# A change to a kernel

A Trainium2 kernel in raw Bass. Each change is traced through the code before it is run; then its result is given, and at the end why.

## The inputs

From the reference program:

~~~python
D_MODEL = 1024
BATCH = 1
SEQ = 512
DEPTH = 1
GRID_W = 64
CTX_LEN = 256
NA_HEADS = 8
NA_HEAD_DIM = 64
NA_WIDTH = NA_HEADS * NA_HEAD_DIM
NA_KH = 8
NA_KW = 16
NA_QB_W = 16
NA_KB_W = NA_QB_W + NA_KW
NA_NCB = GRID_W // NA_QB_W
HG_HEADS = 4
HG_DK = 128
HG_WIDTH = HG_HEADS * HG_DK
HG_CHUNK = 64
MIX_WIDTH = NA_WIDTH + HG_WIDTH
IN_COLS = 3 * NA_WIDTH + 5 * HG_WIDTH
PEER_HEADS = 8
PEER_NKEYS = 128
PEER_EXPERTS = PEER_NKEYS * PEER_NKEYS
PEER_TOPK = 16
PEER_DQ = 256
PEER_BLOCK = 128
N_MOD = 6
EPS = 1e-6
SB_HEADS = 8
SB_HEAD_DIM = 64
SB_WIDTH = SB_HEADS * SB_HEAD_DIM
MLA_HEADS = 8
MLA_NOPE_DIM = 64
MLA_ROPE_DIM = 32
MLA_V_DIM = 64
MLA_Q_RANK = 384
MLA_KV_RANK = 256
MLA_WIDTH = MLA_HEADS * MLA_V_DIM
MLA_QK_DIM = MLA_NOPE_DIM + MLA_ROPE_DIM
Q_BLOCK = 128
ROPE_BASE = 10000.0
SPLITS = (SB_WIDTH, SB_WIDTH, SB_WIDTH, SB_WIDTH,
          MLA_Q_RANK, MLA_KV_RANK, MLA_ROPE_DIM, MLA_WIDTH,
          D_MODEL, D_MODEL)
IN_WIDTH = int(sum(SPLITS))
def setup_inputs(seed=0):
    out = dict(first_inputs(seed))
    for name, value in second_inputs(seed + 1).items():
        if name != "x":
            out[name + "_2"] = value
    return out
def setup_inputs(seed=0):
    import zlib
    import numpy as np
    out = dict(_drawn_inputs(seed))
    spreads = {}
    factors = {'ctx': 2.833,
     'b_mod': 5.407,
     'norm1': 5.118,
     'norm2': 3.796,
     'na_rpb': 8.0,
     'hg_lb': 5.201,
     'hg_norm': 6.613,
     'b_ada_2': 8.0,
     'norm_gain_2': 8.0,
     'q_norm_gain_2': 8.0,
     'w_uq_2': 6.682,
     'kv_norm_gain_2': 8.0,
     'w_ukv_2': 3.224,
     'w_branch_b_2': 3.332,
     'final_norm_gain_2': 2.773}
    for name, (base, spread) in spreads.items():
        noise = np.random.default_rng([zlib.crc32(name.encode()), seed]).standard_normal(out[name].shape)
        drawn = base * np.exp(spread * noise) if base else spread * noise
        out[name] = jnp.asarray(drawn.astype(out[name].dtype))
    for name, factor in factors.items():
        out[name] = (out[name] * factor).astype(out[name].dtype)
    return out
~~~

## The kernel

This version passes the check below. Parts that the changes do not touch are left out, as marked.

~~~python
from contextlib import ExitStack
import numpy as np
import concourse.bass as bass
from concourse import mybir
F32 = mybir.dt.float32
F32R = mybir.dt.float32r
U32 = mybir.dt.uint32
BF16 = mybir.dt.bfloat16
I32 = mybir.dt.int32
ALU = mybir.AluOpType
ACT = mybir.ActivationFunctionType
AX = mybir.AxisListType
P = 128
D = 1024
T = 512
C = 256
# ... lines 17 to 20 left out
HG = 4
# ... lines 22 to 24 left out
NKEYS, TOPK, PH = 128, 16, 8
# ... lines 26 to 31 left out
_COLS = [("c", 8), ("c_ctx", 8), ("c_2", 8), ("b_mod", 48), ("norm1", 8), ("norm2", 8), ("norm_f", 8),
         ("b_ada_2", 24), ("norm_gain_2", 8), ("q_norm_gain_2", 3), ("kv_norm_gain_2", 2),
         ("final_norm_gain_2", 8), ("hg_norm", 4), ("hg_lb", 16)]
# ... lines 35 to 40 left out
def col(k, name, a=0, b=None):
    start, count = COL[name]
    return k.cols[:, start + a:start + (count if b is None else b)]
# ... lines 44 to 64 left out
    def link(ins):
        k.links += 1
        ins.then_inc(k.linked, 1)
        eng.wait_ge(k.linked, k.links)
    return link
def phase_project(k):
    nc, ps = k.nc, k.ps
    with ExitStack() as ctx:
# ... lines 73 to 87 left out
        ctxT = tiles(flat(k.mixT)[:, 0:2048], C)
        spare = tiles(flat(k.mixT)[:, 0:2048], PIECE1)
        c_row, sig = flat(k.mixT)[:, 2048:3072], tiles(flat(k.mixT)[:, 3072:4096], 512)
        row_gate = flat(k.mixT)[:, 3072:4096]
        c_row_2 = flat(k.hgate)[:, 0:1024]
        late_w, vnat = tiles(flat(k.xT)[:, 0:2048], D), tiles(flat(k.xT)[:, 2048:4096], 512)
        sufc = flat(k.xT)[:, 2048:4096].rearrange("p (d h t) -> p d h t", d=2, h=HG)
        pred_f = flat(k.xT)[:, 0:14 * P]
        rx, rc = k.ic[:, 0, :], k.ic[:, 1, 0:C]
        squares = [tiles(flat(k.kT)[:, 0:2048], T), tiles(flat(k.raws)[:, 0:2048], T), tiles(flat(k.kT)[:, 0:2048], C)]
        mod_rows = flat(k.hgate)
        mod_w = [[k.vw[:]], [tiles(k.u_first[:], CHUNK), k.hq[:]], [k.fx[0][:], k.fx[1][:]], [k.ix[:], k.qT[:]]]
# ... lines 100 to 117 left out
        dests = {"in0": lambda n: k.qT[:, n, :], "in1": lambda n: k.kT[:, n, 0:T], "in3": lambda n: k.hq[:, n, :],
                 "in4": lambda n: k.fx[0][:, n, :], "in5": lambda n: k.fx[1][:, n, :], "in7": lambda n: k.hgate[:, n, :]}
# ... lines 120 to 223 left out
        def _(dve):
            link = chain(dve, k)
            dve.wait_ge(load_cols, 16)
            lb0, lb1 = col(k, "hg_lb", 0, 8), col(k, "hg_lb", 8, 16)
# ... lines 228 to 231 left out
            dve.tensor_tensor(sc[:, :, 0], col(k, "c"), sgc[:, 0:8], ALU.mult).then_inc(silu_c, 1)
            dve.tensor_tensor(sc[:, :, 1], col(k, "c_ctx"), sgc[:, 8:16], ALU.mult).then_inc(silu_c, 1)
            dve.wait_ge(lb_exp, 1)
            link(dve.tensor_tensor(lbt[:, 2, :], lbt[:, 0, :], lbt[:, 1, :], ALU.add))
            link(dve.reciprocal(lbt[:, 3, :], lbt[:, 2, :]))
            link(dve.tensor_tensor(lbt[:, 0, :], lbt[:, 0, :], lbt[:, 3, :], ALU.mult))
            link(dve.tensor_scalar(lbt[:, 1, :], lbt[:, 0, :], -1.0, 1.0, ALU.mult, ALU.add))
            for h in range(2):
                dve.wait_ge(squared, h + 1)
                dve.tensor_reduce((rx, row_gate[:, 0:T])[h], squares[h].rearrange("p k t -> p t k"), AX.X, ALU.add).then_inc(gathered, 1)
            dve.wait_ge(squared, 3)
            dve.tensor_reduce(rc, squares[2].rearrange("p k t -> p t k"), AX.X, ALU.add).then_inc(gathered, 1)
# ... lines 244 to 246 left out
            link(dve.reciprocal(rx, rx))
# ... lines 248 to 252 left out
            link(dve.reciprocal(rc, rc))
# ... lines 254 to 256 left out
            b16 = col(k, "b_mod", 0, 16).unsqueeze(2).to_broadcast([P, 16, 2])
            link(dve.tensor_tensor(m1[:], ps[:, 7, 0:32].rearrange("p (j s) -> p j s", s=2), b16, ALU.add))
            g8 = col(k, "norm1").unsqueeze(2).to_broadcast([P, 8, 2])
# ... lines 260 to 285 left out
            def forget_gates(d):
                dve.wait_ge(evac, done_by[at[f"in{4 + d}"] + 3])
                for h in range(HG):
# ... lines 289 to 293 left out
            def context_scan(d):
# ... lines 295 to 299 left out
                for h in range(HG):
# ... lines 301 to 312 left out
            for p in range(NP):
# ... lines 314 to 320 left out
                if p == NP - 2:
# ... lines 322 to 324 left out
                    dve.tensor_tensor(k.mod[:, 16:48], late[:, 0:LATE_MODS], col(k, "b_mod", 16, 48), ALU.add)
                    dve.tensor_tensor(k.ada[:], late[:, LATE_MODS:LATE], col(k, "b_ada_2"), ALU.add)
# ... lines 327 to 336 left out
        def _(act):
# ... lines 338 to 344 left out
            for h in range(2):
                act.wait_ge(load_x[h], 16)
                act.activation(squares[h], k.xT[:, 4 * h:4 * h + 4, :], ACT.Square).then_inc(squared, 1)
            act.wait_ge(load_c, 16)
            act.wait_ge(gathered, 1)
            act.activation(squares[2], ctxT, ACT.Square).then_inc(squared, 1)
# ... lines 351 to 457 left out
def recurrent_steps():
    steps = [("ctx", d, 0) for d in range(2)]
    for unit in range(HG):
# ... lines 461 to 464 left out
def phase_mix(k):
    nc, ps = k.nc, k.ps
# ... lines 467 to 472 left out
    HP = 2
# ... lines 474 to 478 left out
    with ExitStack() as ctx:
# ... lines 480 to 485 left out
        state = sb("ctx_state", [P, 2, HG, P])
        suf = sb("suf", [P, HP, T])
        A = sb("A_diag", [P, HP * TILES, P])
        pred, toep, mask = k.pred, k.toep, k.mask
        first = k.raws[:].rearrange("p r c -> p (r c)")
        aoff = first[:, 0:12 * P].rearrange("p (h i t) -> p h i t", h=HP, i=6)
        pT = first[:, 12 * P:12 * P + 2 * T].rearrange("p (i t) -> p i t", i=2)
        kk, qd, kd = sb("kk", [P, HP, T]), sb("qd", [P, 2, HP, T]), sb("kd", [P, 2, HP, T])
# ... lines 494 to 496 left out
        exped, recip, normed = k.sem("na_exp"), k.sem("na_recip"), k.sem("na_normed")
# ... lines 498 to 503 left out
        av, squares, norm_mm = k.sem("av_done"), k.sem("hg_squares"), k.sem("hg_norm_mm")
        rooted, rin, hg_out = k.sem("hg_rooted"), k.sem("hg_root_in"), k.sem("hg_out")
# ... lines 506 to 515 left out
        def heads(unit):
            return slice(HP * (unit // 2), HP * (unit // 2) + HP)
# ... lines 518 to 520 left out
        def totals(pre, s, d):
# ... lines 522 to 524 left out
            return [x[:, :, at:at + 1].to_broadcast([P, HP * T // (2 * m), m]) for x in (a, b)]
# ... lines 526 to 534 left out
        def _(pool):
            for unit in range(HG):
# ... lines 537 to 565 left out
        def _(pe):
# ... lines 567 to 577 left out
            def turn(i):
                pe.wait_ge(normed, i + 1)
# ... lines 580 to 584 left out
            def values(i):
                h, c = items[i]
                pair = i // 2
                pe.wait_ge(turned_sb, i + 1)
                if i % 2 == 0 and pair:
                    pe.wait_ge(stored, pair)
# ... lines 591 to 596 left out
            def context(d):
                if d:
                    pe.wait_ge(turned_c_sb, 1)
                for i in range(2 * HG):
# ... lines 601 to 605 left out
                for h in range(HG):
# ... lines 607 to 610 left out
            def level(unit, s):
                d, H = unit % 2, HP * (unit // 2)
                if s == 0:
# ... lines 614 to 616 left out
                    elif unit % 2 == 0:
                        pe.wait_ge(rin, HP * (unit // 2))
                    q, key, x = k.hq, kk, H
# ... lines 620 to 623 left out
                if s <= LEV:
                    for h in range(HP):
# ... lines 626 to 633 left out
                elif s == 8:
                    pe.wait_ge(level_cp, n_cp(unit, LEV, 0))
                    for h in range(HP):
# ... lines 637 to 641 left out
                else:
                    pe.wait_ge(level_cp, n_cp(unit, LEV, 1))
                    pe.wait_ge(off_cp, 2 * unit + 1)
                    for h in range(HP):
# ... lines 646 to 650 left out
            def read_out(unit):
                d, H = unit % 2, HP * (unit // 2)
# ... lines 653 to 657 left out
                elif d == 0:
                    pe.wait_ge(hg_out, HP * (unit // 2))
                for h in range(HP):
# ... lines 661 to 673 left out
                    last.then_inc(av, 1)
            def norms(pair):
                for h in range(HP):
                    pe.wait_ge(squares, HP * pair + h + 1)
                    pe.matmul(ps[:, 4 + h, :], k.ones[:], k.mixT[:, 4 + HP * pair + h, :], start=True,
# ... lines 679 to 696 left out
        def _(act):
            def copies(unit, s):
# ... lines 699 to 701 left out
                if s == 8:
                    if unit:
                        act.wait_ge(av, HP * unit)
# ... lines 705 to 709 left out
            def squared(pair):
                for h in range(HP):
                    act.wait_ge(av, 2 * HP * pair + HP + h + 1)
                    act.activation(k.mixT[:, 4 + HP * pair + h, :], ps[:, 6 + h, :], ACT.Square).then_inc(squares, 1)
            def roots(pair):
                for h in range(HP):
                    act.wait_ge(rin, HP * pair + h + 1)
                    root = k.hq[:, HP * pair + h, :]
                    act.activation(root, root, ACT.Sqrt).then_inc(rooted, 1)
            for n in range(SLOTS_N):
# ... lines 720 to 723 left out
                if 0 <= n - 1 < N:
                    act.wait_ge(recip, n)
                    act.activation(s_sb[:, (n - 1) % 3, :], s_sb[:, (n - 1) % 3, :], ACT.Copy,
                                   scale=sums[:, n - 1, 1:2]).then_inc(normed, 1)
# ... lines 728 to 750 left out
                if 0 <= n - 3 < N and (n - 3) % 2:
                    pair = (n - 3) // 2
                    hp, c = divmod(pair, NCB)
                    act.wait_ge(summed, 2 * pair + 2)
                    act.activation(k.mixT[:, hp, :].rearrange("p (r c l) -> p c r l", r=ROWS, c=NCB)[:, c],
                                   ps[:, 3, 0:P].rearrange("p (r l) -> p r l", r=ROWS),
                                   ACT.Copy).then_inc(stored, 1)
        @block.vector
        def _(dve):
            link = chain(dve, k)
            def item(n):
                h, c = items[n]
                dve.wait_ge(table, variant[c] + 1)
                dve.wait_ge(scored, n + 1)
                if n >= 3:
                    dve.wait_ge(turned, n - 2)
                dve.tensor_tensor_reduce(
                    s_sb[:, n % 3, 0:WIN].rearrange("p (r x) -> p r x", r=ROWS),
                    ps[:, n % 2, 0:WIN].rearrange("p (r x) -> p r x", r=ROWS), bias[:, variant[c], :, h, :],
                    1.0, LOWEST, ALU.add, ALU.max, mx[:, n, 0:1]).then_inc(maxed, 1)
                dve.tensor_tensor_reduce(s_sb[:, n % 3, WIN:512], ps[:, n % 2, WIN:512], k.zeros[:, 0:C], 1.0, LOWEST,
                                         ALU.add, ALU.max, mx[:, n, 1:2]).then_inc(maxed, 1)
                dve.wait_ge(maxed, 2 * n + 2)
                dve.tensor_reduce(mx[:, n, 2:3], mx[:, n, 0:2], AX.X, ALU.max, negate=True).then_inc(nmax, 1)
            def inverse(i):
                dve.wait_ge(exped, i + 1)
                dve.reciprocal(sums[:, i, 1:2], sums[:, i, 0:1]).then_inc(recip, 1)
            def copied(unit, s):
                d = unit % 2
                for h in range(HP):
                    dve.wait_ge(level_mm, n_mm(unit, s, h))
                    src = ps[:, 4 + h, :].rearrange("p (i t) -> p i t", t=P)
                    dst = A[:, TILES * h:TILES * (h + 1), :]
                    if s == 0:
                        if unit and h == 0:
                            dve.wait_ge(av, HP * unit)
                        ins = dve.tensor_tensor(dst, src, k.ident[:].unsqueeze(1).to_broadcast([P, TILES, P]), ALU.mult)
                    else:
                        dve.wait_ge(level_cp, n_cp(unit, s - 1, h))
                        ins = dve.copy_predicated(
                            dst, pred[:, d, s - 1, :].unsqueeze(1).to_broadcast([P, TILES, P]), src)
                    ins.then_inc(level_cp, 1)
            def q_free(unit, s):
                m = 10 * unit + s - 1
                if m < 2:
                    return
                if s >= 3:
                    dve.wait_ge(level_mm, n_mm(unit, s - 2))
                elif s == 2:
                    dve.wait_ge(av, HP * unit)
                else:
                    dve.wait_ge(level_mm, n_mm(unit - 1, 9))
            def level(unit, s):
                d, H = unit % 2, heads(unit)
                pre = k.fx[d][:, H, :]
                if s == 0:
                    if unit:
                        dve.wait_ge(k_ready, n_k(unit - 1, 9))
                    dve.tensor_scalar(kk[:], pre, -1.0, 1.0, ALU.mult, ALU.add).then_inc(kk_ready, 1)
                    return
                q_free(unit, s)
                q = qd[:, (10 * unit + s - 1) % 2]
                if 10 * unit + s - 1 < 2:
                    if unit == 0 and s == 1:
                        dve.wait_ge(state_mm, 2)
                    dve.tensor_tensor(q, k.hq[:, H, :], pre, ALU.mult).then_inc(q_ready, 1)
                else:
                    dve.tensor_tensor(halves(q, s, d)[1], halves(k.hq[:, H, :], s, d)[1], halves(pre, s, d)[1],
                                      ALU.mult).then_inc(q_ready, 1)
                tot_s, tot_q = totals(pre, s, d)
                if s < 9:
                    dve.wait_ge(k_ready, n_k(unit, s))
                    side = halves(suf, s, d)[0]
                    dve.tensor_tensor(side, side, tot_q, ALU.mult).then_inc(suf_done, 1)
                    dve.wait_ge(suf_done, n_suf(unit, s))
                dve.wait_ge(q_ready, n_q(unit, s))
                side = halves(pre, s, d)[1]
                link(dve.tensor_tensor(side, side, tot_s, ALU.mult))
                if s - 1 <= LEV:
                    copied(unit, s - 1)
            def read_out(unit):
                q_free(unit, 10)
                dve.tensor_tensor(qd[:, (10 * unit + 9) % 2], k.hq[:, heads(unit), :], k.fx[unit % 2][:, heads(unit), :],
# ... lines 834 to 851 stand in the diff
                              toep[:, :, :, off:off + KB].rearrange("p a h m -> p (a h) m"),
                              mask[:, 0, :].unsqueeze(1).to_broadcast([P, ROWS * NH, KB]), ALU.add).then_inc(table, 1)
            for n in range(SLOTS_N):
# ... lines 855 to 860 stand in the diff
                    item(n)
                if 0 <= n - 1 < N:
                    inverse(n - 1)
# ... lines 864 to 869 stand in the diff
GW2 = EXPERT_TILES * P
UH = 4
UNITS = (T // P) * 2 * PH // UH
DENSE = T - P
SELF = T // P - 1
BATCH = 8
BATCHES = DENSE // BATCH
PER_BLOCK = TOKEN_BLOCK // BATCH
BLOCKS = DENSE // TOKEN_BLOCK
PICKS = PH * TOPK
RING = 5
PICK_AT = 16
TURN_AT = 43
SPREAD_AT = 44
def unit_step(u):
    return OUT_G + 2 + 2 * u if u < 4 else OUT_G + 10 + 9 * (u - 4) // 4
def pick_step(n):
    if n < 44:
        return PICK_AT + (SPREAD_AT - PICK_AT) * n // 44
    if n < 106:
        return SPREAD_AT + BATCHES // EXPERT_TILES * (n - 44) // 62
    return GROUPS - 8 + 8 * (n - 106) // 22
# ... lines 892 to 898 stand in the diff
    pe.matmul(out, wh, ml, start=False, stop=False)
    return pe.matmul(out, wl, mh, start=False, stop=stop)
def phase_peer(k):
    nc, ps = k.nc, k.ps
    TT = T // P
    HH = 2 * PH
    UP = UH // 2
    GE = EXPERT_TILES
    TB = TOKEN_BLOCK
    OUT_T, WQ_T = GE * OUT_G, GE * WQ_G
    with ExitStack() as ctx:
        def sb(name, shape, dt=F32, where=ctx):
            return where.enter_context(nc.sbuf_tensor(name, shape, dt))
        h_high, h_low = sb("h_high", [P, KT, T], F32R), sb("h_low", [P, KT, T], F32R)
        u_raw = [k.u_first, sb("u_second", [P, KT * GW2])]
        u_high, u_low = sb("u_high", [P, 2, KT * GW2], F32R), sb("u_low", [P, 2, KT * GW2], F32R)
        gel = sb("gelu", [P, 4, DENSE])
        h_tok, row_sum = sb("h_by_token", [P, D]), sb("row_sum", [P, D])
        row_no, row_gate, row_dot, row_w = (sb("row_index", [P, PICKS], U32), sb("row_gate", [P, PICKS]),
                                            sb("row_dot", [P, PICKS]), sb("row_weight", [P, PICKS]))
        a2, iota = sb("c_gain", [P, 8]), sb("iota", [P, P, 2], BF16)
        io_int = sb("io_int", [P, P], I32)
        rt = sb("c_root", [P, T])
        with ExitStack() as up:
            qp = sb("peer_q", [P, HH, T], where=up)
            sel = sb("peer_sel", [P, TT, 3, PH * TOPK], where=up)
            rest = up.enter_context(ExitStack())
            keys = sb("peer_keysT", [P, HH, NKEYS], where=rest)
            s_sb = sb("peer_s", [P, 3, UH, NKEYS], where=rest)
            s_cut = sb("peer_s_cut", [P, UH, NKEYS], where=rest)
            cand = sb("peer_cand", [P, UP, TOPK * TOPK], where=rest)
            pick = sb("peer_pick", [P, 2, UP * TOPK, TOPK], where=rest)
            top = sb("peer_top", [P, TT, PH, TOPK], where=rest)
            val = sb("peer_val", [P, UH, TOPK], where=rest)
            ind, indf = sb("peer_ind", [P, UH, TOPK], U32, where=rest), sb("peer_indf", [P, UH, TOPK], where=rest)
            pos, half = sb("peer_pos", [P, UP * TOPK], U32, where=rest), sb("peer_half", [P, 2, UP * TOPK], U32, where=rest)
            small, io16 = sb("peer_small", [P, 2, TT, PH], where=rest), sb("io16", [P, TOPK], I32, where=rest)
            rest.close()
            gs = sb("gates_sb", [P, 2, NKEYS, TB], where=up)
        with ExitStack() as spread:
            ones_of = sb("one_hots", [P, 2, 2, BATCH // 2, P, 2], BF16, where=spread)
            gated = sb("gated_one_hots", [P, 2, 3, BATCH // 2, P, 2], BF16, where=spread)
            gateT = sb("gateT", [P, 2, DENSE], where=spread)
            selT = sb("selT", [P, 5, DENSE], BF16, where=spread)
        v_raw = sb("v_raw", [P, 2, GE, D])
        v_high, v_low = sb("v_high", [P, 2, GE, D], F32R), sb("v_low", [P, 2, GE, D], F32R)
        w = sb("weighted", [P, 2, GE, DENSE])
        w_high, w_low = sb("w_high", [P, 2, GE, DENSE], F32R), sb("w_low", [P, 2, GE, DENSE], F32R)
        squares_1, squares_2 = k.mixT, v_raw[:].rearrange("p a j (h t) -> p (a j h) t", t=T)
        cand_cut = s_cut[:].rearrange("p (h two) n -> p h (two n)", two=2)
        squares, full = qp[:, 0:KT], qp[:, KT:2 * KT]
        quarters = k.mixT[:].rearrange("p (r two) t -> p r (two t)", two=2)
        gr = [x[:, 0:BLOCKS * 2 * GE * TB].rearrange("p (n j t) -> p n j t", n=BLOCKS, j=2 * GE) for x in u_raw]
        e_sq, e_sum, e_eps, e_root, e_y = k.squared, k.summed, k.root_in, k.root_out, k.scaled
        resid = k.sem("c_resid")
        u_in, u_hi, u_split, u_mm, u_ev = k.u_in, k.w_highs, k.w_split, k.sem("u_mm"), k.sem("u_evac")
        h_hi, h_split, keys_in = k.h_highs, k.h_lows, k.sem("peer_keys_loaded")
        s_mm, s_ready, s_used = k.sem("peer_s_mm"), k.sem("peer_s_ready"), k.sem("peer_s_used")
        io_ready, shifted, exped, selected = k.sem("io_ready"), k.sem("top_shifted"), k.sem("top_exp"), k.sem("selected")
        turned, turned_sb = k.sem("sel_turned"), k.sem("sel_turned_sb")
        spilled = k.in_slot
        built, mixed, evac, wrote = k.sem("onehots"), k.sem("gates_mm"), k.sem("gates_evac"), k.sem("gates_written", 2)
        v_in, v_hi, v_split, v_mm = k.sem("v_loaded", 2), k.sem("v_highs"), k.sem("v_split"), k.sem("v_mm")
        g_in, w_in = k.sem("g_loaded", 2), k.sem("w_loaded", 2)
        weighted, w_hi, w_split, d_mm = k.sem("weighted_ready"), k.sem("w_highs"), k.sem("w_split"), k.sem("d_mm")
        e_resid, f_squared, f_added = k.sem("e_resid"), k.sem("f_squared"), k.sem("f_squares_added")
        h_turned, h_tokens = k.sem("h_turned"), k.sem("h_by_token_ready")
        row_in, row_used, indexed = k.sem("row_loaded", RING), k.sem("row_used"), k.sem("row_indexed")
        row_gelu = k.sem("row_gelu")
        v = k.dram["peer_v"].rearrange("(g j p) d -> g p j d", p=P, j=GE)
        gates = k.gates.rearrange("p n (g j) t -> g p n (j t)", j=2 * GE)
        gelu = k.gelu
        order = [SELF] + [tt for tt in range(TT) if tt != SELF]
        per_tile = HH // UH
        units_at = {g: [u for u in range(UNITS) if unit_step(u) == g] for g in range(GROUPS)}
        picks_at = {g: [n for n in range(PICKS) if pick_step(n) == g] for g in range(GROUPS)}
        rows_at = {q: [n for n in range(PICKS) if row_step(n) == q] for q in range(U_G)}
        dots_at = {g: [n for n in range(PICKS) if dot_step(n) == g] for g in range(GROUPS + 1)}
        block = ctx.enter_context(nc.Block())
        def row_of(total):
            slot = total % RING
            return quarters[:, slot, :] if slot < 4 else row_sum[:] if total < PICKS else h_tok[:]
# ... lines 981 to 991 left out
        def _(sp):
# ... lines 993 to 1025 left out
            sp.wait_ge(u_split, OUT_PIECES + WQ_G + U_G - 1)
# ... lines 1027 to 1030 left out
            sp.wait_ge(u_split, OUT_PIECES + WQ_G + U_G)
            gate_pair(1)
            spill(GROUPS - 1)
            for r in range(4):
                sp.wait_ge(spilled[r], 16 * ((PIECES_BEFORE + GE * U_G) // 4))
            for g in range(2, U_G):
                load(g)
                if g % 2 and g // 2 + 1 < U_G // 2:
# ... lines 1039 to 1041 left out
        def _(pool):
# ... lines 1043 to 1046 left out
            def rows_by_index(n, table, total):
                if total >= PICKS and total % RING == 4 and total < PICKS + RING:
                    pool.wait_ge(row_used, PICKS)
# ... lines 1050 to 1054 left out
            for x in range(WQ_G + U_G):
# ... lines 1056 to 1065 left out
            for q in range(U_G):
                for n in rows_at[q]:
                    rows_by_index(n, k.dram["peer_v"], PICKS + n)
        @block.tensor
        def _(pe):
# ... lines 1071 to 1075 left out
            def square_sum(t):
                pe.wait_ge(e_sq, SQUARES_BEFORE + t + 1)
                return pe.matmul(ps[:, 7, :], k.ones[:], squares[:, t, :], start=t == 0, stop=t == KT - 1)
# ... lines 1079 to 1090 left out
            def spread(m):
                pe.wait_ge(built, m + 1)
                for x, bank in gate_banks(m):
                    if x >= 4:
                        pe.wait_ge(evac, x - 3)
                    for i in range(4):
                        pair, j = divmod(x % 2 * 4 + i, 2)
                        for part in range(3):
                            last = pe.matmul(ps[:, bank, i * P:(i + 1) * P], ones_of[:, m % 2, 1, pair, :, j],
                                             gated[:, m % 2, part, pair, :, j], start=part == 0, stop=part == 2)
# ... lines 1101 to 1149 left out
            def down(g):
                pe.wait_ge(v_split, g + 1)
                pe.wait_ge(w_split, g + 1)
                b, final = g % 2, g == U_G - 1
                for n in range(KT):
                    if g == 0 and n < 4:
                        pe.wait_ge(u_ev, WQ_T + GE * U_G - 3 + n)
# ... lines 1157 to 1166 left out
            for g in range(U_G):
                if g == U_G - 1:
                    pe.wait_ge(row_used, 2 * PICKS)
# ... lines 1170 to 1176 left out
        def _(act):
# ... lines 1178 to 1192 left out
            for t in range(KT):
                act.activation(h_high[:, t, :], k.mixT[:, t, :], ACT.Copy).then_inc(h_hi, 1)
            high(1 - OUT_G)
            for t in range(KT):
                act.wait_ge(resid, t + 1)
                act.activation(squares[:, t, :], k.xT[:, t, :], ACT.Square).then_inc(e_sq, 1)
# ... lines 1199 to 1254 left out
            act.wait_ge(row_used, PICKS)
            act.activation(row_dot[:], row_dot[:], ACT.Gelu).then_inc(row_gelu, 1)
            for g in range(1, U_G):
                high_v(g)
                high_w(g)
            for t in range(KT):
                act.wait_ge(e_resid, t + 1)
                act.activation(squares_1[:, t, :], k.xT[:, t, :], ACT.Square).then_inc(f_squared, 1)
                if t == 0:
                    act.wait_ge(v_split, U_G)
                act.activation(squares_2[:, t, :], k.xT[:, t, :], ACT.Square,
                               scale=col(k, "norm_f", t, t + 1)).then_inc(f_squared, 1)
        @block.vector
        def _(dve):
            link = chain(dve, k)
            link(dve.scalar_tensor_tensor(a2[:], k.mod[:, 32:40], 1.0, col(k, "norm2"), ALU.add, ALU.mult))
# ... lines 1271 to 1275 left out
            for t in range(KT):
                dve.wait_ge(h_hi, TILES_BEFORE + t + 1)
                dve.tensor_tensor(h_low[:, t, :], k.mixT[:, t, :], h_high[:, t, :].bitcast(F32), ALU.subtract).then_inc(h_split, 1)
# ... lines 1279 to 1290 left out
            link(dve.reciprocal(rt[:], rt[:]))
# ... lines 1292 to 1356 left out
            def softmax(tts, n):
# ... lines 1358 to 1361 left out
                link(dve.reciprocal(small[:, 1, tts], small[:, 0, tts]))
# ... lines 1363 to 1436 left out
            def row(n):
                total = PICKS + n
# ... lines 1439 to 1447 left out
            for g in range(U_G):
# ... lines 1449 to 1551 left out
def second_block(k):
    nc, ps = k.nc, k.ps
    R, S = slice(NOPE, QKD), slice(QKD, QKD + ROPE)
# ... lines 1555 to 1558 left out
    with ExitStack() as ctx:
# ... lines 1560 to 1565 left out
        M = sb("mqkv", [P, 20, T])
# ... lines 1567 to 1580 left out
        full, squares, rt = M[:, 0:8], M[:, 8:16], M[:, 16]
# ... lines 1582 to 1591 left out
        n_sq, n_sum, n_eps, n_root, n_y, t_high, t_low = (k.sem(f"n2_{x}") for x in (
            "squared", "summed", "mean", "rooted", "scaled", "highs", "lows"))
# ... lines 1594 to 1637 left out
        def _(pe):
# ... lines 1639 to 1715 left out
            def values(n):
                kind, h, i = items[n]
                v, pair = (sv if kind == "stick" else mv), n // 8
                pe.wait_ge(turned_sb, n + 1)
                if n % 8 == 0 and pair >= 2:
                    pe.wait_ge(stored, pair - 1)
                a = DH * (h % 2)
                for j in range(i + 1):
                    last = pe.matmul(ps[a:a + DH, 4 + pair % 2, i * P:(i + 1) * P], v[:, j, h * DH:(h + 1) * DH],
# ... lines 1725 to 1742 left out
            for j in range(ATTENDED, len(TILES2)):
                tile(j)
                kind, n, _ = TILES2[j]
                if kind == "wo" and n >= 2:
                    pe.wait_ge(n_sq, 5 + n - 1)
                    pe.matmul(ps[:, 5, :], k.ones[:], squares[:, n - 2, :], start=n == 2, stop=False)
            for t in (6, 7):
                pe.wait_ge(n_sq, 5 + t + 1)
                last = pe.matmul(ps[:, 5, :], k.ones[:], squares[:, t, :], start=False, stop=t == 7)
            last.then_inc(n_sum, 1)
        @block.scalar
        def _(act):
# ... lines 1755 to 1823 left out
            for j in range(PROJECTED):
# ... lines 1825 to 1836 left out
                if (kind, n) == ("sq", 2):
                    for x, root in enumerate((rtq, rtkv)):
                        act.wait_ge(n_eps, x + 3)
                        act.activation(root, root, ACT.Sqrt).then_inc(n_root, 1)
# ... lines 1841 to 1856 left out
            for j in range(ATTENDED, len(TILES2)):
# ... lines 1858 to 1864 left out
                if kind == "wo":
                    act.wait_ge(dve_read, read_by(BY_DVE, j + 1))
                    act.activation(squares[:, n, :], k.xT[:, n, :], ACT.Square).then_inc(n_sq, 1)
            act.wait_ge(n_eps, 5)
            act.activation(rt, rt, ACT.Sqrt).then_inc(n_root, 1)
            for t in range(KT):
                act.wait_ge(n_y, O0 + t + 1)
                act.activation(full[:, t, :], full[:, t, :], ACT.Copy,
                               scale=col(k, "final_norm_gain_2", t, t + 1)).then_inc(o_done, 1)
        @block.vector
        def _(dve):
# ... lines 1876 to 1947 left out
            def finish(n):
# ... lines 1949 to 1958 left out
                else:
                    link(dve.reciprocal(sums[:, n, 1:2], sums[:, n, 0:1]))
                    dve.tensor_scalar(w[:, n % 3, 0:W], w[:, n % 3, 0:W], sums[:, n, 1:2], None, ALU.mult).then_inc(ready, 1)
            def store(pair):
                dve.wait_ge(summed, 8 * pair + 8)
                if pair == 0:
                    dve.wait_ge(mk_rot, 1)
                o = (so if pair < 4 else mo)[:, pair % 4, :]
                dve.tensor_copy(o, ps[:, 4 + pair % 2, :]).then_inc(stored, 1)
            link(dve.scalar_tensor_tensor(a3[:], k.ada[:, 8:16], 1.0, col(k, "norm_gain_2"), ALU.add, ALU.mult))
            link(dve.tensor_tensor(a3[:], a3[:], col(k, "norm_f"), ALU.mult))
# ... lines 1970 to 1973 left out
            link(dve.reciprocal(rt, rt))
# ... lines 1975 to 1985 left out
            for j in range(PROJECTED):
# ... lines 1987 to 1994 left out
                if (kind, n) == ("sq", 0):
                    dve.wait_ge(n_root, 2)
                    link(dve.reciprocal(rt1, rt1))
                if kind in ("sk", "sv"):
                    t = n + 4 * (kind == "sv")
                    dve.scalar_tensor_tensor(k.xT[:, t, :], k.xT[:, t, :], col(k, "norm_f", t, t + 1), rt1, ALU.mult, ALU.mult)
                if (kind, n) == ("sq", 1):
                    dve.wait_ge(n_sum, 1)
                    for x, (root, bank, size) in enumerate(((rtq, 4, 3 * P), (rtkv, 5, 2 * P))):
                        dve.tensor_scalar(root, ps[:, bank, :], 1.0 / size, EPS, ALU.mult, ALU.add).then_inc(n_eps, 1)
                if (kind, n) == ("sq", 3):
                    dve.wait_ge(n_root, 4)
                    link(dve.reciprocal(rtq, rtq))
                    link(dve.reciprocal(rtkv, rtkv))
                if kind == "sk":
                    for t in ((0, 1), (2,), (3,), (4,))[n]:
                        gain = col(k, "q_norm_gain_2", t, t + 1) if t < 3 else col(k, "kv_norm_gain_2", t - 3, t - 2)
# ... lines 2012 to 2040 left out
            link(dve.reciprocal(rt, rt))
            for t in range(KT):
                dve.tensor_tensor(full[:, t, :], k.xT[:, t, :], rt, ALU.mult).then_inc(n_y, 1)
def build(nc, dram, out):
    with ExitStack() as ctx:
# ... lines 2046 to 2054 left out
        k.ps = ctx.enter_context(nc.psum_tensor("ps", [P, 8, 512], F32))
# ... lines 2056 to 2068 left out
        k.mixT = sb("mixT", [P, KT, T], where=first)
        k.u_first = sb("u_first", [P, KT * EXPERT_TILES * P], where=first)
        k.u_in, k.preds, k.table_in = sem("u_loaded", 2), sem("pred_loaded"), sem("rpb_loaded")
        with ExitStack() as hg:
            k.hq = sb("hq", [P, HG, T], where=hg)
            k.fx = [sb(f"fx{d}", [P, HG, T], where=hg) for d in range(2)]
            k.fc = [k.u_first[:, d * HG * C:(d + 1) * HG * C].rearrange("p (h t) -> p h t", h=HG) for d in range(2)]
            k.hgate = sb("hgate", [P, HG, T], where=hg)
# ... lines 2077 to 2090 left out
        k.gelu = nc.dram_tensor("gelu_up", [U_G, P, EXPERT_TILES, DENSE], F32, kind="Internal").ap()
# ... lines 2092 to 2137 left out
~~~

## The check

Each version is built for the chip and then run in the instruction-level simulator with its race detector on. The run must end, and the outputs must be finite and agree with the reference within bounds. A version can fail by a data race, a semaphore race, a deadlock, NaN or inf, wrong values, a read of memory that it has not written, or a refusal by the build. The simulator fills memory that was never written with NaN and refuses most reads of bytes that still belong to an earlier tile.

## Change 1, to the kernel above

~~~diff
--- before.py
+++ after.py
@@ -834,18 +834,20 @@
                                   ALU.mult).then_inc(q_ready, 1)
             def norms(pair):
                 for h in range(HP):
+                    x = HP * pair + h
+                    dve.wait_ge(squares, HP * pair + h + 1)
+                    dve.scalar_tensor_tensor(k.hgate[:, x, :], ps[:, 6 + h, :], col(k, "hg_norm", x, x + 1), k.hgate[:, x, :],
+                                             ALU.mult, ALU.mult).then_inc(hg_out, 1)
+                for h in range(HP):
                     root = k.hq[:, HP * pair + h, :]
                     dve.wait_ge(norm_mm, HP * pair + h + 1)
                     dve.tensor_scalar(root, ps[:, 4 + h, :], 1.0 / P, EPS, ALU.mult, ALU.add).then_inc(rin, 1)
-                for h in range(HP):
-                    x = HP * pair + h
-                    root = k.hq[:, x, :]
-                    dve.wait_ge(rooted, x + 1)
-                    link(dve.reciprocal(root, root))
-                    dve.scalar_tensor_tensor(root, ps[:, 6 + h, :], col(k, "hg_norm", x, x + 1), root, ALU.mult,
-                                             ALU.mult).then_inc(hg_out, 1)
-                    dve.wait_ge(hg_out, x + 1)
-                    dve.tensor_tensor(k.mixT[:, 4 + x, :], root, k.hgate[:, x, :], ALU.mult)
+            def normed(x):
+                root = k.hq[:, x, :]
+                dve.wait_ge(rooted, x + 1)
+                link(dve.reciprocal(root, root))
+                dve.wait_ge(hg_out, x + 1)
+                dve.tensor_tensor(k.mixT[:, 4 + x, :], root, k.hgate[:, x, :], ALU.mult)
             dve.wait_ge(k.table_in, 32)
             off = TABLE_AT[0]
             dve.tensor_tensor(bias[:, 0].rearrange("p a h m -> p (a h) m"),
@@ -855,6 +857,8 @@
                 for kind, x, s in fill[n]:
                     if kind == "level":
                         level(x, s)
+                        if x == 2 and s in (1, 2):
+                            normed(s - 1)
                     elif kind == "out":
                         read_out(x)
                 if n < N:
@@ -864,6 +868,9 @@
                 for kind, x, s in fill[n]:
                     if kind == "norm":
                         norms(x)
+                        if x == HG // HP - 1:
+                            for h in range(HP):
+                                normed(HP * x + h)
 OUT_G, WQ_G = 4, 8
 U_G = NKEYS // EXPERT_TILES
 GROUPS = OUT_G + WQ_G + U_G
@@ -892,7 +899,7 @@
 def dot_step(n):
     return pick_step(n) + 1
 def row_step(n):
-    return n * (U_G - 3) // PICKS
+    return 1 + n * (U_G - 3) // PICKS
 def split3(pe, out, weights, moving, start, stop):
     (wh, wl), (mh, ml) = weights, moving
     pe.matmul(out, wh, mh, start=start, stop=False)
~~~

### Trace

1. The diff, in order.
 - `norms(pair)` in `phase_mix`: the PSUM read of `ps[:, 6 + h, :]` moves to the front, waits `squares`, and writes `k.hgate[:, x, :]` instead of `root`; it increments `hg_out`. The `rin` loop is unchanged.
 - New `normed(x)`: waits `rooted`, reciprocal on `k.hq[:, x, :]`, waits `hg_out`, writes `k.mixT[:, 4 + x, :]`.
 - Slot loop, first fill pass: `normed(0)` after `level(2, 1)` and `normed(1)` after `level(2, 2)`.
 - Slot loop, last fill pass: for pair 1, `normed(2)` and `normed(3)` follow `norms(1)`.
 - `row_step` in the last phase: each value grows by 1.

2. Is the new read of banks 6 and 7 ordered after its producer? In `squared(pair)` ACT does `act.wait_ge(av, 2 * HP * pair + HP + h + 1)`, reads `ps[:, 6 + h, :]`, writes mixT and increments `squares`. DVE waits `squares >= HP * pair + h + 1`: 1 and 2 for pair 0, 3 and 4 for pair 1. PE's write reaches DVE through ACT's completion. While DVE reads bank 6, ACT may read bank 7; the Trainium skill's PSUM page puts a collision on one bank and quadrant, so those two are apart. ACT's own bank 6 read has finished at `squares` = 1. Ordered.

3. Can PE overwrite bank 6 or 7 too soon, now that `hg_out` comes earlier? `read_out(2)` on PE waits `hg_out >= HP * (2 // 2)` = 2. The increments sit on the two instructions that read banks 6 and 7, so value 2 means that both reads are done, and both ACT reads before them. Later instructions read only SBUF. The new form still counts 1, 2 in pair 0 and 3, 4 in pair 1.

4. Banks 4 and 5: `dve.tensor_scalar(root, ps[:, 4 + h, :], ...)` keeps its `norm_mm` wait and `rin` increment, and PE waits `rin >= 2` at unit 2, s = 0. Nothing changes on that edge.

5. Is the operand set legal? `scalar_tensor_tensor` has one PSUM tensor, an SBUF `[P, 1]` scalar and an SBUF tensor; output is SBUF. The page allows at most one PSUM tensor input to VectorE, and this has one. All start at partition 0. Output and second input are the same bytes with the same pattern, element by element. `sb("hgate", [P, HG, T])` has 4 slices, and x runs 0 to 3. The PSUM source rules out a 2-port mode, so the overlap warning on split halves does not bite.

6. Who writes `k.hgate` before this read? `dests["in7"]` puts it there in `phase_project`; the old code read the same slices in this function. The new read comes earlier within `norms`, but still in `phase_mix`. No printed line of `phase_mix` writes hgate, and none but the final multiply read it. `mod_rows` and `c_row_2` alias it only in the earlier phase. Each slice is modified once, so no factor is applied twice.

7. Is the arithmetic kept? Before: (ps × gain × 1/root) × hgate. After: (ps × gain × hgate) × 1/root. It is the same product with different rounding order only.

8. Does the name `normed` break anything? `phase_mix` has a semaphore `normed = k.sem("na_normed")`. The new `def normed(x)` lies inside `_(dve)` and is local there. PE's `turn` and ACT's `then_inc(normed, 1)` are in other functions and see the semaphore. In the DVE function, `item`, `inverse`, `copied`, `q_free`, `level`, `read_out` and the slot loop use `maxed`, `nmax`, `recip` and others, never the semaphore. With the hunks, every line of that function stands visible. The shadowing is harmless.

9. Does `normed(0)` come after `norms(0)` in DVE order? The `fill` contents are left out, but printed waits fix this: `level(2, 1)` ends with `copied(2, 0)`, which waits `level_mm` for unit 2, s = 0; PE enters that level after `rin >= 2`, produced only by `norms(0)`. A `norms(0)` behind `level(2, 1)` would have hung the passing version, so it is ahead. `normed(1)` is later still.

10. Can the new waits hang? `normed(0)` waits `rooted >= 1`, `normed(1)` waits 2. ACT's `roots(0)` needs `rin` 1 and 2, both issued. The old DVE waited for `rooted` inside `norms(0)` itself, so ACT must reach `roots(0)` without anything DVE does later. The new wait is later and therefore weaker. The new `squares` wait precedes `rin`, but PE's `norms` needs the same `squares` before `norm_mm`, so no new cycle forms. For pair 1, `normed(2)` waits `rooted >= 3` after both `rin` increments, as before.

11. Do the delayed operands survive? Between `norms(0)` and `normed(1)`, unit 2 uses `heads(2)` = slice(2, 4), so hq heads 0 and 1 are neither read nor written by `level`. `kk`, `qd`, `suf` and `A` are separate tensors. ACT's `stored` writes `k.mixT[:, hp, :]` with `hp` below 4, the norm path uses 4 and up. Pair 1 squares go to mixT 6 and 7, while `normed(0)` and `normed(1)` write 4 and 5.

12. Is mixT 4 + x still being read when `normed` writes it? PE's norm matmul reads it and signals `norm_mm`; DVE's `rin`, then ACT's `rooted`, follow that. `normed` waits `rooted`. The reciprocal goes through `link`, a semaphore wait, and `hg_out >= x + 1` covers the hgate write. The vector page says that the DRAIN after each op does not make a DVE read-after-write safe and that a semaphore does; both of these have one.

13. `row_step`. EXPERT_TILES is not printed, but `squares_2` regroups `v_raw` `[P, 2, GE, D]` into slices of 512: 2 × GE × 2 = 8 = KT gives GE = 2, so U_G = 64. PICKS = 16 × 8 = 128. Old: n × 61 // 128, 0 to 60. New: n = 0 gives 1, n = 64 gives 1 + 30 = 31, n = 127 gives 1 + 60 = 61. `rows_at` covers q in 0..63, so no pick is dropped and `rows_at[0]` is an empty list.

14. Does Pool change? Its loop issues rows in n order under nested q with nothing else in the printed loop body, so totals 128 to 255 come in the same sequence and ring slots match. `total % RING` is untouched.

15. Does DVE deliver `row_used` = 256 in time? PE waits for it at g = 63. The DVE loop lines that use `rows_at` are left out. If it uses `rows_at[g]`, the last row is at g = 61, two groups ahead of the wait. ACT issues `row_gelu` before its loop from g = 1. Nothing printed puts that Gelu behind DVE work at g = 1: it needs `row_used >= PICKS`, from the earlier dot rows. No cycle appears in the printed lines; a cycle in the unseen ones remains a residual risk.

16. Weighing: no space grows, no new tensor appears. The riskiest access is the early in-place write of `k.hgate` from banks 6 and 7; `dve.wait_ge(squares, HP * pair + h + 1)` closes its start and PE's `hg_out` wait closes its end. The deferred hq root is closed by `heads(2)` being disjoint. The forecast is a pass, with the unseen DVE row loop as the main doubt.

Verdict before the run: it passes the check (chance of passing: 86 in 100).

### Result

The version passed the check.

## Why change 1 passed

A near version failed with a data race:

~~~text
PsumBankConflict: PSUM bank conflict (core 0): Activation READ(ps) and the earlier DVE READ(ps) both use PSUM bank 6, partitions 0-31, and nothing orders them: the earlier instruction is DVE instruction #448 and engine Activation is only synchronized with DVE instructions through #447.
[cut]
~~~

From that version to this one:

~~~diff
--- before.py
+++ after.py
@@ -836,5 +836,5 @@
                 for h in range(HP):
                     x = HP * pair + h
-                    dve.wait_ge(av, 2 * HP * pair + HP + h + 1)
+                    dve.wait_ge(squares, HP * pair + h + 1)
                     dve.scalar_tensor_tensor(k.hgate[:, x, :], ps[:, 6 + h, :], col(k, "hg_norm", x, x + 1), k.hgate[:, x, :],
                                              ALU.mult, ALU.mult).then_inc(hg_out, 1)
~~~

The weakest place is the DVE read of `ps[:, 6 + h, :]`, which the change moves to the front of `norms`. ACT's `squared` reads the same bank: `act.activation(k.mixT[:, 4 + HP * pair + h, :], ps[:, 6 + h, :], ACT.Square).then_inc(squares, 1)`. The Trainium skill's PSUM page counts two engines reading one bank and quadrant at once as a collision, so the two reads need an order although neither writes.

Here `dve.wait_ge(squares, HP * pair + h + 1)` gives it. `squares` is incremented by ACT's read itself, so DVE reads bank 6 + h only after that read has finished. PE's write is covered too, because ACT waited on `av` first.

In the near version DVE waited on `av` at `2 * HP * pair + HP + h + 1`, the same value that ACT waits for. One PE increment released both engines onto one bank. The message reports this: Activation and DVE reads of bank 6, partitions 0-31, with DVE instruction #448 unordered against ACT. The one line that differs is that wait.

Before the change, the read came after `norm_mm` and `rooted`, both downstream of `squares`. Moving it ahead of them removed that indirect order, so the direct wait is needed.

On a chip. No chip run of this version is shown, and a pass in the simulator leaves that open.

The trace in hindsight. The forecast was right. Step 2 decided it: it named the ACT read, the `squares` increment and the bank-and-quadrant rule. Step 3 closed the other end, PE's overwrite, through `hg_out` at 2.

Step 3 is false at "Later instructions read only SBUF": the `rin` loop that follows in `norms` reads `ps[:, 4 + h, :]`. Those are banks 4 and 5, so the conclusion about banks 6 and 7 stands.

Step 13 recounts: GE = 2, U_G = 64, values 1 to 61.

Steps 9 and 10 inferred order from waits with `fill` left out; step 15 guessed at the left-out row loop. The pass settles both doubts for the simulator.

To carry over. When a PSUM read is moved ahead of the waits that used to order it, check every other engine that reads the same bank and quadrant, and give the two reads an order, for instance by making the moved read wait on that engine's completion increment; a wait on the shared producer's does not order them.
